# A change to a kernel

A Trainium2 kernel in Tile. Each change is traced through the code before it is run; then its result is given, and at the end why.

## The inputs

From the reference program:

~~~python
D_MODEL = 1024
BATCH = 1
SEQ = 128
DEPTH = 2
DEC_BATCH = 1
DEC_SEQ = 256
PAST_LEN = 128
GRID_W = 64
D_MIX = 1024
EPS = 1e-6
ROPE_THETA = 10000.0
NEG_INF = -1e30
N_MOD = 9
D_FF = 2816
QBLOCK = 128
H_A = 4
KV_A = 2
G_A = H_A // KV_A
HD_A = 64
WINDOW_A = 128
BLOCK_A = 128
H_B = 4
DK_B = 64
DV_B = 64
CHUNK_B = 16
H_C = 4
Q_LORA_C = 256
KV_LORA_C = 128
NOPE_C = 64
ROPE_C = 32
V_C = 64
POOL_WINDOWS = (2, 4, 8, 16)
POOL_GROUPS = 4
POOL_CH = 64
SPLIT_SIZES = (H_A * HD_A, KV_A * HD_A, KV_A * HD_A,
               H_B * DK_B, H_B * DV_B, H_B * DK_B, H_B * DK_B, H_B * DV_B,
               Q_LORA_C, KV_LORA_C, ROPE_C,
               POOL_GROUPS * POOL_CH)
SPLIT_POINTS = tuple(int(s) for s in np.cumsum(SPLIT_SIZES)[:-1])
D_IN = int(sum(SPLIT_SIZES))
kernel_name = "hybrid_prefix_diffusion_trunk_step"
~~~

The reference program's inputs, by name, type and shape:

~~~text
x_prompt: float32 [1, 128, 1024]
x_sample: float32 [1, 256, 1024]
c: float32 [1, 1024]
c_ctx: float32 [1024]
cache_attn_k: float32 [1, 2, 2, 128, 64]
cache_attn_v: float32 [1, 2, 2, 128, 64]
state_hgrn: float32 [1, 2, 2, 4, 64, 64]
cache_mla_ckv: float32 [1, 2, 128, 128]
cache_mla_krope: float32 [1, 2, 128, 32]
w_ada: float32 [2, 1024, 9216]
b_ada: float32 [2, 9216]
norm_sub: float32 [2, 3, 1024]
w_ffn_gate: float32 [2, 2, 1024, 2816]
w_ffn_up: float32 [2, 2, 1024, 2816]
w_ffn_down: float32 [2, 2, 2816, 1024]
w_in: float32 [2, 1024, 2464]
w_out: float32 [2, 1024, 1024]
attn_sink: float32 [2, 4]
hgrn_lb_logits: float32 [2, 2, 256]
hgrn_out_norm: float32 [2, 64]
mla_q_norm: float32 [2, 256]
mla_kv_norm: float32 [2, 128]
mla_w_uq: float32 [2, 256, 384]
mla_w_ukv: float32 [2, 128, 512]
pool_w: float32 [2, 4, 64, 64]
pool_scale: float32 [2, 256]
final_norm: float32 [1024]
~~~

## The kernel

This version passes the check below. Parts that the changes do not touch are left out, as marked.

~~~python
import numpy as np
import concourse.bass as bass
import concourse.tile as tile
from concourse import mybir
from concourse._compat import with_exitstack
F32 = mybir.dt.float32
F32R = mybir.dt.float32r
U8 = mybir.dt.uint8
AF = mybir.ActivationFunctionType
ALU = mybir.AluOpType
AX = mybir.AxisListType
PSUM = bass.MemoryType.PSUM
P = 128
D = 1024
KD = D // P
TP, TS = 128, 256
T = TP + TS
NL = 2
NF = 22
HF = NF // 2
EPS = 1e-6
NEG = -1e30
SIDE = [
    [("DVE", 0, 4, 7, 12), ("DVE", 0, 3, 13, 18), ("DVE", 0, 5, 19, 24), ("DVE", 0, 7, 25, 30), ("DVE", 0, 6, 31, 37),
     ("PE", 0, 2, 0, 9)],
    [("DVE", 0, 8, 2, 10), ("DVE", 1, 1, 11, 16), ("DVE", 1, 0, 17, 23), ("DVE", 1, 2, 24, 30), ("DVE", 1, 4, 31, 37)],
    [("DVE", 1, 3, 8, 13), ("DVE", 1, 7, 14, 19), ("DVE", 1, 6, 20, 26), ("DVE", 1, 5, 27, 34)],
    [("DVE", 1, 8, 1, 9)]]
BLOCKS = ("ff", "fb", "bg", "bq", "ckv", "cq", "aq", "akv", "dh", "bi")
HALVES = [(n, c) for n in BLOCKS for c in range(2)]
KR = ("ckv", 1)
WIDE = [h for h in HALVES if h != KR]
OUT_PARTS = ((4, 5, 6, 7), (2, 3, 0, 1))
LOGEXP = "natural_log_exp_and_others"
O1, O2 = 8, 8 + TP + 8
PADT = O2 + TS + 8
@with_exitstack
def trunk(ctx, tc, a):
    nc = tc.nc
    V, S, G, PE = nc.vector, nc.scalar, nc.gpsimd, nc.tensor
    const = ctx.enter_context(tc.tile_pool(name="const", bufs=1))
    sb = ctx.enter_context(tc.tile_pool(name="sb", bufs=1))
    ps = ctx.enter_context(tc.tile_pool(name="ps", bufs=1, space=PSUM))
    cnt = [0]
    def nm(s):
        cnt[0] += 1
        return f"{s}_{cnt[0]}"
    def dbank(s):
        return ps.tile([P, 512], F32, tag="d", name=nm(s), bufs=2)
    def bank(s):
        return ps.tile([P, 512], F32, tag="b", name=nm(s), bufs=2)
    def hbank(s):
        return ps.tile([P, 2, 512], F32, tag="hb", name=nm(s), bufs=1)
    def xbank(s):
        return ps.tile([P, 2, 512], F32, tag="xb", name=nm(s), bufs=1)
    NSLOT = {"H": 14, "M": 8, "S": 8}
    WIDTH = {"H": 2 * T, "M": 2 * T, "S": 512}
    def slot(grp, s, *shapes, dt=F32):
        t, o, out = sb.tile([P, WIDTH[grp]], dt, tag=grp, name=nm(s), bufs=NSLOT[grp]), 0, []
        for sh in shapes:
            n = int(np.prod(sh))
            v = t[:, o:o + n]
            if len(sh) == 2:
                v = v.rearrange("p (a b) -> p a b", a=sh[0])
            elif len(sh) == 3:
                v = v.rearrange("p (a b c) -> p a b c", a=sh[0], b=sh[1])
            out.append(v)
            o += n
        assert o <= WIDTH[grp], (s, o)
        return out if len(out) > 1 else out[0]
    def one(s, dt=F32):
        return sb.tile([P, T], dt, tag="one", name=nm(s), bufs=4)
    def tiny(grp, s, n):
        return sb.tile([P, 8], F32, tag="tiny" + grp, name=nm(s), bufs=7)[:, :n]
    def cload(name, shape):
        t = const.tile(list(shape), F32, tag="c_" + name, name="c_" + name)
        nc.sync.dma_start(out=t, in_=a[name])
        return t
    NX = T + 2
    hh = const.tile([P, KD, NX], F32R, tag="hh", name="hh")
    hl = const.tile([P, KD, NX], F32R, tag="hl", name="hl")
    cT = cload("cT", [P, KD, 2])
    cpad = const.tile([P, KD, 32], F32, tag="cpad", name="cpad")
    V.memset(cpad, 0.0)
    S.activation(cpad[:, :, 0:2], cT, AF.Silu)
    ones = const.tile([P, P], F32, tag="ones", name="ones")
    V.memset(ones, 1.0)
    epsb = const.tile([P, 1], F32, tag="epsb", name="epsb")
    V.memset(epsb, EPS)
    mods = [const.tile([P, 72, 2], F32, tag=f"mod{l}", name=f"mod{l}") for l in range(NL)]
    def load_w(src, s):
        t = sb.tile([P, 1024], F32, tag="raw", name=nm("raw" + s), bufs=5)
        n = src.shape[-1]
        nc.sync.dma_start(out=t[:, :n], in_=src)
        return t[:, :n]
    def ada_end(l, n, acc):
        row = sb.tile([P, 256], F32, tag="adarow", name=nm("adarow"), bufs=1)
        V.tensor_copy(row, acc[:, :256])
        tr = bank("adat")
        for j in range(2):
            PE.transpose(tr[:, j * P:(j + 1) * P], row[:, j * P:(j + 1) * P], ident)
        V.tensor_tensor(
            mods[l][:, n * 8:(n + 1) * 8, :].rearrange("p (g j) t -> p j g t", g=4),
            tr[:, :256].rearrange("p (j g t) -> p j g t", j=2, g=4)[:, :, :, 0:2],
            bada[:, l, n * 8:(n + 1) * 8].rearrange("p (g j) -> p j g", g=4).unsqueeze(3).to_broadcast([P, 2, 4, 2]),
            op=ALU.add)
    def ada_load(l, n, k):
        return load_w(a["w_ada"][l, k * P:(k + 1) * P, n * D:(n + 1) * D], "ada")
    def ada_pe(l, n):
        acc = bank("ada")
        for k in range(KD):
            t = ada_load(l, n, k)
            for g in range(4):
                PE.matmul(acc[32 * g:32 * g + 32, :256], cpad[:, k, :], t[:, g * 256:(g + 1) * 256],
                          start=(k == 0), stop=(k == KD - 1))
            yield
        ada_end(l, n, acc)
        yield
    requests = {}
    def requests_of():
        for v in range(2):
            for z in range(2):
                t = slot("S", "req", (512,))
                nc.sync.dma_start(out=t, in_=a["c"][v:v + 1, z * 512:(z + 1) * 512].to_broadcast([P, 512]))
                S.activation(t, t, AF.Silu)
                requests[v, z] = t
        yield
    def ada_dve(l, n):
        sums = sb.tile([P, KD, 2, 2], F32, tag="adasum", name=nm("adasum"), bufs=2)
        for k in range(KD):
            t = load_w(a["w_adaT"][l, n, k], "ada")
            for v in range(2):
                for z in range(2):
                    V.scalar_tensor_tensor(xbank("junk")[:, 0, :], t[:, z * 512:(z + 1) * 512], 1.0, requests[v, z],
                                           op0=ALU.mult, op1=ALU.mult, accum_out=sums[:, k, v, z:z + 1])
            if k == KD - 1:
                m = mods[l][:, n * 8:(n + 1) * 8, :]
                V.tensor_tensor(m, sums[:, :, :, 0], sums[:, :, :, 1], op=ALU.add)
                V.tensor_tensor(m, m, bada[:, l, n * 8:(n + 1) * 8].unsqueeze(2).to_broadcast([P, KD, 2]), op=ALU.add)
            yield
    def coef(l, s):
        m = mods[l]
        at = const.tile([P, KD, 2], F32, tag=f"A{l}{s}", name=f"A{l}{s}")
        V.scalar_tensor_tensor(
            at, m[:, (3 * s + 1) * 8:(3 * s + 2) * 8, :], 1.0,
            norms[:, l, s, :].unsqueeze(2).to_broadcast([P, KD, 2]), op0=ALU.add, op1=ALU.mult)
        return at, m[:, 3 * s * 8:(3 * s + 1) * 8, :]
    def gate(l, s):
        gt = const.tile([P, KD, 2], F32, tag=f"G{l}{s}", name=f"G{l}{s}")
        V.tensor_scalar(gt, mods[l][:, (3 * s + 2) * 8:(3 * s + 3) * 8, :], 1.0 if s == 1 else 0.5, None, op0=ALU.mult)
        return gt
    def split_w(raw, s):
        n = raw.shape[-1]
        hi = sb.tile([P, 1024], F32R, tag="hi", name=nm("hi" + s), bufs=5)[:, :n]
        lo = sb.tile([P, 1024], F32R, tag="lo", name=nm("lo" + s), bufs=4)[:, :n]
        S.activation(hi, raw, AF.Copy)
        V.tensor_tensor(lo, raw, hi, op=ALU.subtract)
        return hi, lo
    def weights(src, s):
        return split_w(load_w(src, s), s)
    def mm3(out, w, o, x, first, last):
        wh, wl = w[0][:, o:o + P], w[1][:, o:o + P]
        PE.matmul(out, wh, x[0], start=first, stop=False)
        PE.matmul(out, wh, x[1], start=False, stop=False)
        PE.matmul(out, wl, x[0], start=False, stop=last)
    def split_act(src, hi, lo):
        S.activation(hi, src, AF.Copy)
        V.tensor_tensor(lo, src, hi, op=ALU.subtract)
    def rstd_of(dst, acc, n):
        S.activation(dst, acc, AF.Ln, bias=epsb, scale=1.0 / n)
        S.activation(dst, dst, AF.Exp, scale=-0.5)
        return dst
    class Sumsq:
        def __init__(self, apart=0):
            self.n, self.apart = 0, apart
        def add(self, k):
            if self.n == 0:
                self.acc = one("ssq")
                S.activation(self.acc, x[k], AF.Square)
            else:
                sq = one("sq")
                S.activation(sq, x[k], AF.Square)
                if self.n < KD - self.apart:
                    (V if self.n == KD - 1 else G).tensor_tensor(self.acc, self.acc, sq, op=ALU.add)
                self.last = sq
            self.n += 1
        def end(self):
            b = bank("ms")
            PE.matmul(b[:, :T], ones, self.acc, start=True, stop=not self.apart)
            if self.apart:
                PE.matmul(b[:, :T], ones, self.last, start=False, stop=True)
            return rstd_of(sb.tile([P, T], F32, tag="rstd", name=nm("rstd"), bufs=1), b[:, :T], D)
    def log_exp():
        tc.keep_in_program_order(S.preload_act_table_set(LOGEXP))
    def act_table(f):
        tc.keep_in_program_order(S.preload_act_table(f))
    GROUPS = ((0, slice(0, TP)), (1, slice(TP, T)))
    def shift(bt):
        S.activation(hh[:, :, T:], bt, AF.Copy)
        V.tensor_tensor(hl[:, :, T:], bt, hh[:, :, T:], op=ALU.subtract)
    def scaled(k, at):
        for g, cs in GROUPS:
            S.activation(hh[:, k, cs], x[k][:, cs], AF.Copy, scale=at[:, k, g:g + 1])
            V.scalar_tensor_tensor(hl[:, k, cs], x[k][:, cs], at[:, k, g:g + 1], hh[:, k, cs],
                                   op0=ALU.mult, op1=ALU.subtract)
    def normed(dst, b, rstd, f, ps=slice(0, P)):
        sh = tiny("s", "sh", 2)
        V.tensor_copy(sh[ps], b[ps, T:NX])
        V.tensor_tensor(dst[ps], b[ps, :T], rstd[ps], op=ALU.mult)
        for g, cs in GROUPS:
            S.activation(dst[ps, cs], dst[ps, cs], f, bias=sh[ps, g:g + 1])
    def add_x(k, b, gt):
        for g, cs in GROUPS:
            V.scalar_tensor_tensor(x[k][:, cs], b[:, cs], gt[:, k, g:g + 1], x[k][:, cs], op0=ALU.mult, op1=ALU.add)
    def ffn(l, i, rstd, ab, nxt, side, hook=None):
        side = side()
        gt = None
        ssq = Sumsq(int(l == NL - 1 and i == 1))
        h = [None] * KD
        def hidden(k):
            t, xr = slot("M", "h", (2, T), dt=F32R), one("xr")
            at, bt = ab
            for g, cs in GROUPS:
                V.scalar_tensor_tensor(xr[:, cs], x[k][:, cs], at[:, k, g:g + 1], rstd[:, cs],
                                       op0=ALU.mult, op1=ALU.mult)
                S.activation(t[:, 0, cs], xr[:, cs], AF.Identity, bias=bt[:, k, g:g + 1])
                V.scalar_tensor_tensor(t[:, 1, cs], xr[:, cs], bt[:, k, g:g + 1], t[:, 0, cs],
                                       op0=ALU.add, op1=ALU.subtract)
            h[k] = (t[:, 0, :], t[:, 1, :])
        for half in range(2):
            act = []
            for fi in range(HF):
                f = half * HF + fi
                w = [weights(a["w_gu"][l, i, f, :, z * D:(z + 1) * D], "gu") for z in range(2)]
                bg, bu = dbank("g"), dbank("u")
                early = f < 4
                order = [(z, k) for z in range(2) for k in range(KD)]
                if f == 0:
                    order.sort(key=lambda zk: zk[1])
                for z, k in order:
                    mm3((bg, bu)[z][:, :NX if early else T], w[z], k * P,
                        (hh[:, k, :], hl[:, k, :]) if early else h[k], k == 0, k == KD - 1)
                g, u = one("g"), one("u")
                if early:
                    sh = tiny("s", "sh", 2)
                    normed(g, bg, rstd, AF.Silu)
                    V.tensor_copy(sh, bu[:, T:NX])
                    V.tensor_tensor(u, bu[:, :T], rstd, op=ALU.mult)
                    for q, cs in GROUPS:
                        V.scalar_tensor_tensor(u[:, cs], u[:, cs], sh[:, q:q + 1], g[:, cs], op0=ALU.add, op1=ALU.mult)
                    for k in range(f * KD // 4, (f + 1) * KD // 4):
                        hidden(k)
                else:
                    S.activation(g, bg[:, :T], AF.Silu)
                    V.tensor_tensor(u, g, bu[:, :T], op=ALU.mult)
                if fi % 2 == 0:
                    ah = slot("H", "ah", (2, T), dt=F32R)
                    al = slot("H", "al", (2, T), dt=F32R)
                act.append((ah[:, fi % 2, :], al[:, fi % 2, :]))
                split_act(u, *act[-1])
                if f == NF - 1:
                    log_exp()
                if hook and f == 2:
                    hook()
                side()
            if gt is None:
                gt = gate(l, 2 * i)
            for j in range(KD):
                b = dbank("dn")
                fi = 0
                for z, n in ((0, 6), (1, 5)):
                    src = a["w_dn"][l, i, half, j]
                    w = weights(src[:, :6 * P] if z == 0 else src[:, 6 * P:], "dn")
                    for o in range(n):
                        mm3(b[:, :T], w, o * P, act[fi], fi == 0, fi == HF - 1)
                        fi += 1
                add_x(j, b, gt)
                if half == 1:
                    nxt(j)
                    ssq.add(j)
                side()
        return ssq
    done = {}
    def wait(*keys):
        while any(k not in done for k in keys):
            yield None
    def run(streams):
        live = [[t0, i, g] for i, (t0, g) in enumerate(streams)]
        while live:
            live.sort(key=lambda e: e[:2])
            e = live[0]
            try:
                d = next(e[2])
            except StopIteration:
                live.pop(0)
                continue
            if d is None:
                later = [o[0] for o in live if o is not e]
                assert later, "streams wait for each other"
                e[0] = max(e[0], min(later)) + 0.01
            else:
                e[0] += d
    def attend(tg, q_of, k_of, v_of, scale, dst, sink=None):
        for blk in range(3):
            kts = [0] if blk == 0 else [1, 2, 3]
            nk = len(kts) * P
            sc = xbank("sc")
            for u in range(2):
                PE.matmul(sc[:, u, :nk], q_of(u, blk), k_of(u, blk), start=True, stop=True)
            if sink is not None and blk > 0:
                cs = slice(P, 2 * P) if blk == 1 else slice(0, P)
                V.tensor_tensor(sc[:, :, cs], sc[:, :, cs],
                                amask[:, blk - 1, :].unsqueeze(1).to_broadcast([P, 2, P]), op=ALU.add)
            mx, ng, sm = (tiny(tg, s, 2) for s in ("mx", "ng", "sm"))
            V.tensor_reduce(mx, sc[:, :, :nk], axis=AX.X, op=ALU.max)
            if sink is not None:
                V.scalar_tensor_tensor(ng, mx, -scale, nsink[:, sink[0], sink[1]], op0=ALU.mult, op1=ALU.min)
            else:
                V.tensor_scalar(ng, mx, -scale, None, op0=ALU.mult)
            p = slot("M", "p", (2, 3 * P))
            for u in range(2):
                S.activation(p[:, u, :nk], sc[:, u, :nk], AF.Exp, scale=scale, bias=ng[:, u:u + 1],
                             accum_out=sm[:, u:u + 1])
            if sink is not None:
                es = tiny(tg, "es", 2)
                V.tensor_tensor(es, ng, sinkb[:, sink[0], sink[1]], op=ALU.add)
# ... lines 327 to 329 left out
            for u in range(2):
                S.activation(p[:, u, :nk], p[:, u, :nk], AF.Copy, scale=sm[:, u:u + 1])
            yield 4.0
            pt = slot("M", "pt", (2, 3 * P))
            for u in range(2):
                tr = bank("tr")
                for i in range(len(kts)):
                    PE.transpose(tr[:, i * P:(i + 1) * P], p[:, u, i * P:(i + 1) * P], ident)
                S.activation(pt[:, u, :nk], tr[:, :nk], AF.Copy)
            bo = bank("po")
            for i, kt in enumerate(kts):
                for u in range(2):
                    PE.matmul(bo[64 * u:64 * u + 64, :P], v_of(u, kt), pt[:, u, i * P:(i + 1) * P],
                              start=(i == 0), stop=(i == len(kts) - 1))
            S.activation(dst(blk), bo[:, :P], AF.Copy)
            yield 2.5
    def mixers(l, rstd, gt, ab, nxt):
        at, bt = ab
        done.clear()
        res = {}
        mix = {}
        def put(name, v):
            done[name] = True
            res[name] = v
        HELD = [j for j in OUT_PARTS[0] if j in (0, 1, 6, 7)]
        def finish(j, src):
            if j in HELD:
                hi, lo = hh[:, j, :T], hl[:, j, :T]
            else:
                t = slot("M" if j in (4, 5) else "H", "mix", (2, T), dt=F32R)
                hi, lo = t[:, 0, :], t[:, 1, :]
            split_act(src, hi, lo)
            mix[j] = (hi, lo)
            done["mix", j] = True
        lw = sb.tile([P, 2048], F32, tag="lw", name=nm("lw"), bufs=1)
        nc.sync.dma_start(out=lw, in_=a["lw"][l])
        wuq = lw[:, :1024].rearrange("p (c h n) -> p c h n", c=2, h=4)
        wuk = lw[:, 1024:1280].rearrange("p (c n) -> p c n", c=2)
        wuv = lw[:, 1280:1536]
        wpl = lw[:, 1536:1792].rearrange("p (c n) -> p c n", c=2)
        wkr = lw[:, 1792:].rearrange("p (k n) -> p k n", k=KD)
        ssq = Sumsq()
        def narrow(b):
            w = sb.tile([P, 2, KD, 32], F32, tag="wkr", name=nm("wkr"), bufs=1)
            for q in range(2):
                V.tensor_tensor(w[:, q], wkr, at[:, :, q:q + 1].to_broadcast([P, KD, 32]), op=ALU.mult)
            for h in range(2):
                parts = [(w[:, q], lambda k, cs=cs: x[k][:, cs], cs) for q, cs in GROUPS]
                parts.append((wkr, lambda k: bt[:, k, :], slice(T, NX)))
                for n, (wt, xt, cs) in enumerate(parts):
                    for g in range(4):
                        k = 4 * h + g
                        PE.matmul(b[32 * g:32 * g + 32, cs], wt[:, k, :], xt(k), start=(h == 0 and n == 0),
                                  stop=(h == 1 and n == 2))
        def dense():
            for n, (name, c) in enumerate(HALVES):
                b = dbank("in")
                if (name, c) == KR:
                    narrow(b)
                else:
                    w = weights(a["w_in"][l, WIDE.index((name, c))], "in")
                    for k in range(KD):
                        mm3(b[:, :NX], w, k * P, (hh[:, k, :], hl[:, k, :]), k == 0, k == KD - 1)
                take[name](c, b)
                yield 4.0 if n < 6 else 1.5 if (name, c) == KR else 6.84
            done["in"] = True
            for ph, ks in enumerate(OUT_PARTS):
                for jj in range(4):
                    for z in range(2):
                        j = 2 * jj + z
                        w = weights(a["w_out"][l, ph, jj, :, z * 512:(z + 1) * 512], "out")
                        b = dbank("out")
                        for n, k in enumerate(ks):
                            yield from wait(("mix", k))
                            mm3(b[:, :T], w, n * P, mix[k], n == 0, n == 3)
                        add_x(j, b, gt)
                        if ph == 1:
                            nxt(j)
                            ssq.add(j)
                        yield 2.6
        F = [slot("H", "F", (2, T)) for _ in range(2)]
# ... lines 411 to 416 left out
        def take_f(d):
            def f(c, b):
                normed(F[c][:, d, :], b, rstd, AF.Sigmoid)
            return f
        def take_g(c, b):
            g, t, sh = gb[c][:, 0, :], one("g"), tiny("s", "sh", 2)
            V.tensor_copy(sh, b[:, T:NX])
            V.tensor_tensor(t, b[:, :T], rstd, op=ALU.mult)
            for q, cs in GROUPS:
                S.activation(g[:, cs], t[:, cs], AF.Sigmoid, bias=sh[:, q:q + 1])
                V.scalar_tensor_tensor(g[:, cs], t[:, cs], sh[:, q:q + 1], g[:, cs], op0=ALU.add, op1=ALU.mult)
            if c == 1:
                log_exp()
                put("F", True)
        def take_bq(c, b):
            normed(gb[c][:, 1, :], b, rstd, AF.Identity)
            put(("bq", c), True)
        def take_bi(c, b):
            t = one("bi")
            normed(t, b, rstd, AF.Identity)
            if c == 0:
                res["vn"] = slot("H", "vn", (3, 256))
            bt = bank("vn")
            for i in range(3):
                PE.transpose(bt[:, i * P:(i + 1) * P], t[:, i * P:(i + 1) * P], ident)
            S.activation(res["vn"][:, :, c * P:(c + 1) * P], bt[:, :T].rearrange("p (i v) -> p i v", i=3), AF.Copy)
            if c == 1:
                done["vn"] = True
        def take_aq(c, b):
            normed(qa[:, c, :], b, rstd, AF.Identity)
            put(("aq", c), True)
        def take_akv(c, b):
            if c == 0:
                normed(ka[:, :T], b, rstd, AF.Identity)
                put("ak", True)
            else:
                av = one("av")
                normed(av, b, rstd, AF.Identity)
                put("av", av)
        def take_dh(c, b):
            dh, sh = slot("S", "dh", (PADT,)), tiny("s", "sh", 2)
            G.memset(dh, 0.0)
            V.tensor_copy(sh, b[:, T:NX])
            for g, cs in GROUPS:
                d = dh[:, O1:O1 + TP] if g == 0 else dh[:, O2:O2 + TS]
                V.tensor_tensor(d, b[:, cs], rstd[:, cs], op=ALU.mult)
                S.activation(d, d, AF.Identity, bias=sh[:, g:g + 1])
            put(("dh", c), dh)
# ... lines 465 to 483 left out
        def take_cq(c, b):
            if c == 0:
                res["cq"] = slot("M", "cq", (2, T))
            normed(res["cq"][:, c, :], b, rstd, AF.Identity)
            if c == 1:
                done["cq"] = True
        take = {"ff": take_f(0), "fb": take_f(1), "bg": take_g, "aq": take_aq, "akv": take_akv, "bq": take_bq, "bi": take_bi,
                "dh": take_dh, "ckv": take_ckv, "cq": take_cq}
        def halves(t, m):
            v = t.rearrange("p (b z m) -> p b z m", z=2, m=m)
            return v[:, :, 0, :], v[:, :, 1, :]
        def flat(t):
            return t.rearrange("p a b -> p (a b)")
        A, B = slice(P, 2 * P), slice(2 * P, 3 * P)
        Pt, St = slice(0, P), slice(P, T)
        def hgrn(c):
# ... lines 500 to 514 left out
            kd, near = slot("H", "kd", (T,), (2, 96))
            def products(b2, qe, ke, n, flip, at):
                for t3 in range(3):
                    for u in range(2):
                        us = slice(64 * u, 64 * u + 64)
                        for g in range(P // n):
                            o = at(t3, g ^ flip)
                            ks, ts = (t3 * P + n * z for z in (g, g ^ flip))
                            PE.matmul(b2[n * g:n * g + n, u, o:o + n], ke[us, ks:ks + n], qe[us, ts:ts + n],
                                      start=True, stop=True)
# ... lines 525 to 655 left out
        def mla():
# ... lines 657 to 668 left out
            def keys(c):
# ... lines 670 to 677 left out
                vc = slot("S", "vc", (4, P))
                b = bank("vc")
                for kt in range(4):
                    PE.matmul(b[:, kt * P:(kt + 1) * P], ckv[:, kt * P:(kt + 1) * P], wuv[:, c * P:(c + 1) * P],
                              start=True, stop=True)
                S.activation(flat(vc), b, AF.Copy)
                return out, vc
            kv = keys(0)
# ... lines 686 to 688 left out
            so = slot("M", "so", (2, T))
            bm = bank("qm")
            for c in range(2):
                S.activation(so[:, c, :], cq[:, c, :], AF.Square)
# ... lines 693 to 699 left out
            for c in range(2):
# ... lines 701 to 705 left out
                for u in range(2):
                    b = bank("uq")
                    for cc in range(2):
                        PE.matmul(b[:, :T], wuq[:, cc, 2 * c + u, :], cq[:, cc, :], start=(cc == 0), stop=(cc == 1))
                    S.activation(qc[:, u, :], b[:, :T], AF.Copy)
                rt = slot("S", "rt", (2, TS))
                V.tensor_tensor(rt[kx], qc[ky, :, TP:], trigC[ky, :].unsqueeze(1).to_broadcast([32, 2, TS]), op=ALU.mult)
# ... lines 713 to 715 left out
                yield 3.0
                yield from attend("M", lambda u, blk: qc[:96, u, blk * P:(blk + 1) * P],
                                  lambda u, blk: kc[u][:96, 0:P] if blk == 0 else kc[u][:96, P:],
                                  lambda u, kt: vc[:, kt, u * 64:(u + 1) * 64],
                                  96 ** -0.5, lambda blk: qc[:, 0, blk * P:(blk + 1) * P])
                finish(4 + c, qc[:, 0, :])
        def swapped(dst):
            t = slot("S", "rr", (512,))[:, :TS]
            for z in range(4):
                G.dma_start(out=t[32 * z:32 * z + 32, :], in_=dst[32 * (z ^ 1):32 * (z ^ 1) + 32, TP:T])
            return t
        def rope(dst, t):
            V.tensor_tensor(t, t, sinA, op=ALU.mult)
            V.tensor_tensor(dst[:, TP:T], dst[:, TP:T], cosA, op=ALU.mult)
            V.tensor_tensor(dst[:, TP:T], dst[:, TP:T], t, op=ALU.add)
        def attention():
            ts = []
            for c in range(2):
                yield from wait(("aq", c))
                ts.append(swapped(qa[:, c, :]))
                yield 3.0
            for c in range(2):
                rope(qa[:, c, :], ts[c])
                yield 1.5
            yield from wait("ak")
            G.dma_start(out=a["o_k"][l], in_=ka[:, :TP])
            t = swapped(ka)
            yield 6.0
            rope(ka, t)
            yield 1.5
            yield from wait("av")
            bt = bank("vt")
            for i in range(3):
                PE.transpose(bt[:, i * P:(i + 1) * P], res["av"][:, i * P:(i + 1) * P], ident)
            S.activation(va[:, 0:3, :].rearrange("p i v -> p (i v)"), bt[:, :T], AF.Copy)
            G.dma_start(out=a["o_v"][l], in_=va[:, 0, :])
            yield 1.0
            for c in range(2):
                yield from attend("A", lambda u, blk: qa[64 * u:64 * u + 64, c, blk * P:(blk + 1) * P],
                                  lambda u, blk: ka[64 * u:64 * u + 64, 0:P] if blk == 0 else ka[64 * u:64 * u + 64, P:],
                                  lambda u, kt: va[:, kt, 64 * u:64 * u + 64],
                                  0.125, lambda blk: qa[:, c, blk * P:(blk + 1) * P],
                                  sink=(l, slice(2 * c, 2 * c + 2)))
            if 0 in HELD:
                yield from wait("in")
            for c in range(2):
                finish(c, qa[:, c, :])
        def pool(c):
            yield from wait(("dh", c))
            dh, d2, d3 = res["dh", c], slot("S", "d2", (PADT,)), slot("S", "d3", (PADT,))
            def win(dst, src, w, s):
                n0, n1 = w, PADT - w
                G.tensor_tensor(dst[:, n0:n1], src[:, n0 - s[0]:n1 - s[0]], src[:, n0 + s[1]:n1 + s[1]], op=ALU.add)
            def mean(t, u):
                us, ns = slice(64 * u, 64 * u + 64), slice(O1, O2 + TS)
                G.tensor_tensor(d2[us, ns], t[us, ns], invc[us, c, ns], op=ALU.mult)
                G.tensor_tensor(d2[us, ns], d2[us, ns], dh[us, ns], op=ALU.subtract)
            win(d2, dh, 1, (1, 0))
            win(d3, d2, 2, (1, 1))
            if c == 1:
                win(d2, d3, 4, (2, 2))
                win(d3, d2, 8, (4, 4))
            mean(d2, 0)
            mean(d3, 1)
            yield 8.0
            b = bank("pl")
            for o, n, r in ((O1, TP, 0), (O2, TS, TP)):
                PE.matmul(b[:, r:r + n], wpl[:, c, :], d2[:, o:o + n], start=True, stop=True)
            S.activation(dh[:, :T], b[:, :T], AF.Copy, scale=pscale[:, l, c:c + 1])
            yield from wait("in")
            finish(6 + c, dh[:, :T])
            yield 1.0
        run([(0.0, dense()), (0.0, hgrn(0)), (60.0, hgrn(1)), (0.0, attention()), (0.0, mla()),
             (0.0, pool(0)), (0.0, pool(1))])
        return ssq
    ident = cload("ident", [P, P])
    first = ada_pe(0, 1)
    for k in range(KD - 1):
        next(first)
    bada = cload("b_ada", [P, NL, 72])
    norms = cload("norm_sub", [P, NL, 3, KD])
    list(first)
    first = ada_pe(0, 0)
    x = []
    for k in range(KD):
        x.append(const.tile([P, T], F32, tag=f"x{k}", name=f"x{k}"))
        nc.sync.dma_start(out=x[k], in_=a["xT"][:, k, :])
        next(first)
    list(first)
    log_exp()
    at, bt = coef(0, 0)
    ssq = Sumsq()
    for k in range(KD):
        scaled(k, at)
        ssq.add(k)
    shift(bt)
    later = {}
    def load_later():
        for name, shape in (("final_norm", [P, KD]), ("blockones", [P, P]), ("krsum", [P, 64]), ("cosA", [P, TS]),
                            ("sinA", [P, TS]), ("trigC", [P, TS]), ("amask", [P, 2, P]),
                            ("invc", [P, 2, PADT]), ("sink", [P, NL, 4]), ("lb_logits", [P, NL, 4]),
                            ("hgrn_norm", [P, NL]), ("q_norm", [P, NL, 2]), ("kv_norm", [P, NL]),
                            ("pool_scale", [P, NL, 2])):
            later[name] = cload(name, shape)
        bm, t = const.tile([P, 512], U8, tag="bmask", name="bmask"), slot("S", "bmf", (512,))
        nc.sync.dma_start(out=t, in_=a["bmask"])
        V.tensor_copy(bm, t)
        later["bmask"] = bm
    def lower_bounds():
        lbl = later["lb_logits"]
        def small(s):
            return const.tile([P, NL, 4], F32, tag=s, name=s)
        lbe, lb, lbc, ns = (small(s) for s in ("lbe", "lb", "lbc", "nsink"))
        lbm = const.tile([P, 4], F32, tag="lbm", name="lbm")
        V.tensor_tensor(lbm, lbl[:, 0, :], lbl[:, 1, :], op=ALU.max)
        V.tensor_tensor(lbe, lbl, lbm.unsqueeze(1).to_broadcast([P, NL, 4]), op=ALU.subtract)
        S.activation(lbe, lbe, AF.Exp)
        V.tensor_tensor(lbm, lbe[:, 0, :], lbe[:, 1, :], op=ALU.add)
        V.reciprocal(lbm, lbm)
        V.tensor_tensor(lbe, lbe, lbm.unsqueeze(1).to_broadcast([P, NL, 4]), op=ALU.mult)
        V.tensor_tensor(lb[:, 0, :], lbe[:, 0, :], lbe[:, 0, :], op=ALU.subtract)
        V.tensor_tensor(lb[:, 1, :], lbe[:, 0, :], lbe[:, 1, :], op=ALU.add)
        V.tensor_tensor(lb[:, 1, :], lb[:, 1, :], lbe[:, 0, :], op=ALU.subtract)
        V.tensor_scalar(lbc, lb, -1.0, 1.0, op0=ALU.mult, op1=ALU.add)
        V.tensor_scalar(lb, lb, 2.0 ** -62, None, op0=ALU.max)
        V.tensor_scalar(ns, later["sink"], -1.0, None, op0=ALU.mult)
        later.update(lb=lb, lbc=lbc, nsink=ns)
    def side(units):
        places = [[] for _ in range(NF + 2 * KD)]
        for by, l, n, p0, p1 in units:
            g = (ada_pe if by == "PE" else ada_dve)(l, n)
            for k in range(KD):
                places[p0 + k * (p1 + 1 - p0) // KD].append(g)
            if by == "PE":
                places[p1 + 1].append(g)
        first = min([NF] + [u[3] for u in units if u[0] == "DVE"])
        places[max(first - 2, 0)].insert(0, requests_of())
        todo = iter(places)
        def f():
            for g in next(todo):
                next(g)
        return f
    coefs = {}
    def coefs_of(l, s):
        if (l, s) not in coefs:
            coefs[l, s] = coef(l, s)
        return coefs[l, s]
    def before(l, s):
        def f(j):
            if l < NL:
                at, bt = coefs_of(l, s)
                if j == 0:
                    shift(bt)
                scaled(j, at)
        return f
    rstd = ssq.end()
    act_table(AF.Silu)
    ssq = ffn(0, 0, rstd, (at, bt), before(0, 1), lambda: side(SIDE[0]), load_later)
    lower_bounds()
    fnorm, bones, krsum, cosA, sinA, trigC, amask, invc = (later[s] for s in (
        "final_norm", "blockones", "krsum", "cosA", "sinA", "trigC", "amask", "invc"))
    sinkb, hnorm, qnorm, kvnorm, pscale = (later[s] for s in ("sink", "hgrn_norm", "q_norm", "kv_norm", "pool_scale"))
    bmask, lb, lbc, nsink = (later[s] for s in ("bmask", "lb", "lbc", "nsink"))
    for l in range(NL):
        if l > 0:
            rstd = ssq.end()
            act_table(AF.Silu)
            ssq = ffn(l, 0, rstd, coefs_of(l, 0), before(l, 1), lambda: side(SIDE[2]))
        gt = gate(l, 1)
        rstd = ssq.end()
        act_table(AF.Sigmoid)
        ssq = mixers(l, rstd, gt, coefs_of(l, 1), before(l, 2))
        rstd = ssq.end()
        act_table(AF.Silu)
        ssq = ffn(l, 1, rstd, coefs_of(l, 2), before(l + 1, 0), lambda: side(SIDE[2 * l + 1]))
    rstd = ssq.end()
    for k in range(KD):
        if k % 2 == 0:
            y = slot("M", "y", (2, T))
        V.scalar_tensor_tensor(y[:, k % 2, :], x[k], fnorm[:, k:k + 1], rstd, op0=ALU.mult, op1=ALU.mult)
        if k % 2 == 1:
            nc.sync.dma_start(out=a["o_y"][:, k - 1:k + 1, :], in_=y)
_OUTS = {
    "o_y": (P, KD, T), "o_k": (NL, P, TP), "o_v": (NL, TP, P), "o_hgrn": (NL, 2, P, 2, 64),
    "o_ckv": (NL, P, TP), "o_kr": (NL, 32, TP),
}
def _swap_cols(w, n):
    return np.concatenate([w[..., n:], w[..., :n]], axis=-1)
def _tables():
    f32 = np.float32
    def angles(dim):
        n = dim // 4
        inv = f32(10000.0) ** (-np.arange(n, dtype=f32) / f32(n))
        t = np.arange(TS)
        return np.concatenate([(t // 64).astype(f32)[:, None] * inv, (t % 64).astype(f32)[:, None] * inv], axis=1)
    c = {}
    ang = angles(64).T
    c["cosA"] = np.tile(np.cos(ang), (4, 1))
    c["sinA"] = np.tile(np.concatenate([-np.sin(ang), np.sin(ang)]), (2, 1))
    ang = angles(32).T
    c["trigC"] = np.concatenate([np.zeros((64, TS)), np.tile(np.cos(ang), (2, 1)), -np.sin(ang), np.sin(ang)])
    i = np.arange(P)
    c["ident"] = np.eye(P)
    j = np.arange(32)
    c["krsum"] = np.concatenate([i[:, None] % 32 == j[None, :], i[:, None] % 32 == (j[None, :] ^ 16)], axis=1)
    c["blockones"] = (i[:, None] // 64 == i[None, :] // 64)
    c["amask"] = np.stack([np.where(i[None, :] <= i[:, None], 0, NEG), np.where(i[None, :] >= i[:, None], 0, NEG)], 1)
    inv = np.zeros((P, 2, PADT))
    for g, w in enumerate((2, 4, 8, 16)):
        for o, n in ((O1, TP), (O2, TS)):
            t = np.arange(n)
            cnt = np.clip(t - w // 2 + w, 0, n) - np.clip(t - w // 2, 0, n)
            inv[64 * (g % 2):64 * (g % 2) + 64, g // 2, o:o + n] = f32(1) / cnt.astype(f32)
    c["invc"] = inv
    c = {k: np.ascontiguousarray(v, dtype=f32) for k, v in c.items()}
    xr = i[:, None] % 32 ^ i[None, :32]
    near = [np.tile((xr >> n) == 1, (1, 3)) for n in range(1, 5)]
    own = (i[:, None] // 32 == i[None, :] // 32) & (i[:, None] != i[None, :])
    c["bmask"] = np.concatenate(near + [own], axis=1).astype(f32)
    return c
def _layout(x_prompt, x_sample, c, c_ctx, cache_attn_k, cache_attn_v, state_hgrn, cache_mla_ckv, cache_mla_krope,
            w_ada, b_ada, norm_sub, w_ffn_gate, w_ffn_up, w_ffn_down, w_in, w_out, attn_sink, hgrn_lb_logits,
            hgrn_out_norm, mla_q_norm, mla_kv_norm, mla_w_uq, mla_w_ukv, pool_w, pool_scale, final_norm):
    d = {}
    d["xT"] = np.concatenate([x_prompt[0], x_sample[0]]).reshape(T, KD, P).transpose(2, 1, 0)
    d["cT"] = np.stack([c_ctx, c[0]]).reshape(2, KD, P).transpose(2, 1, 0)
    d["w_ada"] = w_ada
    d["w_adaT"] = w_ada.reshape(NL, D, 9, KD, P).transpose(0, 2, 3, 4, 1)
    d["c"] = np.stack([c_ctx, c[0]])
    d["b_ada"] = b_ada.reshape(NL, 72, P).transpose(2, 0, 1)
    d["norm_sub"] = norm_sub.reshape(NL, 3, KD, P).transpose(3, 0, 1, 2)
    d["final_norm"] = final_norm.reshape(KD, P).T
    gu = np.stack([w_ffn_gate, w_ffn_up], axis=2).reshape(NL, 2, 2, KD, P, NF, P)
    d["w_gu"] = gu.transpose(0, 1, 5, 4, 2, 3, 6).reshape(NL, 2, NF, P, 2048)
    dn = w_ffn_down.reshape(NL, 2, 2, HF, P, KD, P)
    d["w_dn"] = dn.transpose(0, 1, 2, 5, 4, 3, 6).reshape(NL, 2, 2, KD, P, HF * P)
    sp = dict(zip(("aq", "ak", "av", "bq", "bi", "ff", "fb", "bg", "cq", "ckv", "ckr", "dh"),
                  np.split(w_in, np.cumsum([256, 128, 128, 256, 256, 256, 256, 256, 256, 128, 32])[:11], axis=2)))
    aq = sp["aq"].reshape(NL, D, 4, 64)[:, :, [0, 2, 1, 3]].reshape(NL, D, 256)
    w_kr = sp["ckr"].reshape(NL, KD, P, 32).transpose(0, 2, 1, 3).reshape(NL, P, KD * 32)
    def tr(*ws):
        w = np.concatenate(ws, axis=2).reshape(NL, KD, P, -1, P)
        return list(w.transpose(3, 0, 2, 1, 4).reshape(-1, NL, P, 1024))
    cols = {"ff": (sp["ff"],), "fb": (sp["fb"],), "bg": (sp["bg"],), "bq": (sp["bq"],), "aq": (aq,),
            "akv": (sp["ak"], sp["av"]), "ckv": (sp["ckv"],), "cq": (sp["cq"],), "dh": (sp["dh"],), "bi": (sp["bi"],)}
    cols = {n: tr(*ws) for n, ws in cols.items()}
    d["w_in"] = np.stack([cols[n][c] for n, c in WIDE], axis=1)
    wo = w_out.reshape(NL, 16, 64, D)
    wo = np.concatenate([wo[:, [0, 2, 1, 3]], wo[:, 4:]], axis=1).reshape(NL, KD, P, 4, 2, P)
    wo = wo.transpose(0, 3, 2, 4, 1, 5)
    d["w_out"] = np.stack([wo[:, :, :, :, list(ks)] for ks in OUT_PARTS], axis=1).reshape(NL, 2, 4, P, 1024)
    d["sink"] = np.broadcast_to(attn_sink[:, [0, 2, 1, 3]], (P, NL, 4))
    d["lb_logits"] = hgrn_lb_logits.reshape(NL, 2, 2, P).transpose(3, 0, 1, 2).reshape(P, NL, 4)
    d["hgrn_norm"] = np.concatenate([hgrn_out_norm, hgrn_out_norm], axis=1).T
    d["q_norm"] = mla_q_norm.reshape(NL, 2, P).transpose(2, 0, 1)
    d["kv_norm"] = mla_kv_norm.T
    uq = mla_w_uq.reshape(NL, 2, P, 4, 96)
    uq = np.concatenate([uq, _swap_cols(uq[..., 64:], 16)], axis=-1).transpose(0, 2, 1, 3, 4).reshape(NL, P, 1024)
    ukv = mla_w_ukv.reshape(NL, P, 4, 128)
    uk, uv = ukv[..., :64].reshape(NL, P, 256), ukv[..., 64:].reshape(NL, P, 256)
    pw = np.zeros((NL, 2, 2, 64, 2, 64), pool_w.dtype)
    for u in range(2):
        pw[:, :, u, :, u, :] = pool_w.reshape(NL, 2, 2, 64, 64)[:, :, u]
    d["lw"] = np.concatenate([uq, uk, uv, pw.reshape(NL, 2, P, P).transpose(0, 2, 1, 3).reshape(NL, P, 256), w_kr], axis=2)
    d["pool_scale"] = pool_scale.reshape(NL, 2, P).transpose(2, 0, 1)
    d["kcT"] = cache_attn_k[0].transpose(0, 1, 3, 2).reshape(NL, P, P)
# ... lines 982 to 990 left out
def kernel(**inputs):
# ... lines 992 to 997 left out
    for name, v in laid.items():
        v = np.ascontiguousarray(v)
        arrays["in_" + name] = v
        aps[name] = nc.dram_tensor("in_" + name, v.shape, mybir.dt.from_np(v.dtype), kind="ExternalInput").ap()
    for name, shape in _OUTS.items():
        aps[name] = nc.dram_tensor(name, shape, F32, kind="ExternalOutput").ap()
# ... lines 1004 to 1009 left out
    st = r["o_hgrn"].reshape(1, NL, 2, 2, 64, 2, 64).transpose(0, 1, 5, 2, 3, 4, 6).reshape(1, NL, 2, 4, 64, 64)
    ckv = r["o_ckv"].transpose(0, 2, 1)[None]
    kr = r["o_kr"].transpose(0, 2, 1)[None]
    out = (y[None, :TP], y[None, TP:], k, v, st, ckv, kr)
    return tuple(np.ascontiguousarray(o) for o in out)
~~~

## The check

Each version is built for the chip and then run in the instruction-level simulator with its race detector on. The run must end, and the outputs must be finite and agree with the reference within bounds. A version can fail by a data race, a semaphore race, a deadlock, NaN or inf, wrong values, a read of memory that it has not written, or a refusal by the build. The simulator fills memory that was never written with NaN and refuses most reads of bytes that still belong to an earlier tile. Tile gives a tile its slot at its first write; tiles of one tag take their slots in the order in which the code first writes them, while other ready work may be reordered; a deadlock over slots is found when the kernel is built.

## Change 1, to the kernel above

~~~diff
--- before.py
+++ after.py
@@ -22,10 +22,11 @@
 NEG = -1e30
 SIDE = [
     [("DVE", 0, 4, 7, 12), ("DVE", 0, 3, 13, 18), ("DVE", 0, 5, 19, 24), ("DVE", 0, 7, 25, 30), ("DVE", 0, 6, 31, 37),
-     ("PE", 0, 2, 0, 9)],
+     ("PE", 0, 2, 4, 11)],
     [("DVE", 0, 8, 2, 10), ("DVE", 1, 1, 11, 16), ("DVE", 1, 0, 17, 23), ("DVE", 1, 2, 24, 30), ("DVE", 1, 4, 31, 37)],
     [("DVE", 1, 3, 8, 13), ("DVE", 1, 7, 14, 19), ("DVE", 1, 6, 20, 26), ("DVE", 1, 5, 27, 34)],
     [("DVE", 1, 8, 1, 9)]]
+NB = 3
 BLOCKS = ("ff", "fb", "bg", "bq", "ckv", "cq", "aq", "akv", "dh", "bi")
 HALVES = [(n, c) for n in BLOCKS for c in range(2)]
 KR = ("ckv", 1)
@@ -212,7 +213,7 @@
     def add_x(k, b, gt):
         for g, cs in GROUPS:
             V.scalar_tensor_tensor(x[k][:, cs], b[:, cs], gt[:, k, g:g + 1], x[k][:, cs], op0=ALU.mult, op1=ALU.add)
-    def ffn(l, i, rstd, ab, nxt, side, hook=None):
+    def ffn(l, i, rstd, ab, nxt, side, hook=None, given=()):
         side = side()
         gt = None
         ssq = Sumsq(int(l == NL - 1 and i == 1))
@@ -231,10 +232,13 @@
             act = []
             for fi in range(HF):
                 f = half * HF + fi
-                w = [weights(a["w_gu"][l, i, f, :, z * D:(z + 1) * D], "gu") for z in range(2)]
-                bg, bu = dbank("g"), dbank("u")
-                early = f < 4
+                early = f < 4 + (len(given) > 0) * 2
                 order = [(z, k) for z in range(2) for k in range(KD)]
+                if f < len(given):
+                    (bg, bu), order = given[f], []
+                else:
+                    w = [weights(a["w_gu"][l, i, f, :, z * D:(z + 1) * D], "gu") for z in range(2)]
+                    bg, bu = dbank("g"), dbank("u")
                 if f == 0:
                     order.sort(key=lambda zk: zk[1])
                 for z, k in order:
@@ -248,8 +252,10 @@
                     V.tensor_tensor(u, bu[:, :T], rstd, op=ALU.mult)
                     for q, cs in GROUPS:
                         V.scalar_tensor_tensor(u[:, cs], u[:, cs], sh[:, q:q + 1], g[:, cs], op0=ALU.add, op1=ALU.mult)
-                    for k in range(f * KD // 4, (f + 1) * KD // 4):
-                        hidden(k)
+                    n = max(f - len(given), -1)
+                    for k in range(n * KD // 3, (n + 1) * KD // 3) if given else range(f * KD // 4, (f + 1) * KD // 4):
+                        if k >= 0:
+                            hidden(k)
                 else:
                     S.activation(g, bg[:, :T], AF.Silu)
                     V.tensor_tensor(u, g, bu[:, :T], op=ALU.mult)
@@ -260,7 +266,7 @@
                 split_act(u, *act[-1])
                 if f == NF - 1:
                     log_exp()
-                if hook and f == 2:
+                if hook and f == 6:
                     hook()
                 side()
             if gt is None:
@@ -788,27 +794,65 @@
         run([(0.0, dense()), (0.0, hgrn(0)), (60.0, hgrn(1)), (0.0, attention()), (0.0, mla()),
              (0.0, pool(0)), (0.0, pool(1))])
         return ssq
+    at, bt = const.tile([P, KD, 2], F32, tag="A00", name="A00"), mods[0][:, 0:8, :]
+    hb0, xb0 = hbank("first"), xbank("first")
+    given = [(dbank("g"), dbank("u")), (hb0[:, 0, :], hb0[:, 1, :]), (xb0[:, 0, :], xb0[:, 1, :])]
+    ssq = Sumsq()
+    x = [const.tile([P, T], F32, tag=f"x{k}", name=f"x{k}") for k in range(KD)]
+    parts, raws = {}, {}
+    def part_loads(k):
+        parts[k] = []
+        for h in range(4):
+            t = slot("H", "ada", (512,))
+            nc.sync.dma_start(out=t, in_=a["w_ada0"][k, h])
+            parts[k].append(t)
+        nc.sync.dma_start(out=x[k], in_=a["xT"][:, k, :])
+        raws[k] = load_w(a["w_gu0"][k], "gu")
+    def part_sums(k):
+        acc = bank("ada")
+        for h in range(2):
+            for g in range(4):
+                kk = 4 * h + g
+                t = parts[k][kk // 2]
+                tc.keep_in_program_order(PE.matmul(acc[32 * g:32 * g + 32, :256], cpad[:, kk, :],
+                                                   t[:, (kk % 2) * 256:(kk % 2 + 1) * 256], start=(h == 0), stop=(h == 1)))
+        row = slot("M", "row", (256,))
+        S.activation(row, acc[:, :256], AF.Copy)
+        parts[k] = row
+    def part_ends(k):
+        tr, row = bank("adat"), parts[k]
+        for z in range(2):
+            tc.keep_in_program_order(PE.transpose(tr[:, z * P:(z + 1) * P], row[:, z * P:(z + 1) * P], ident))
+        m = sb.tile([P, 2, 2], F32, tag="adam", name=nm("adam"), bufs=2)
+        V.tensor_reduce(m, tr[:, :256].rearrange("p (z g t) -> p z t g", z=2, g=4)[:, :, 0:2, :], axis=AX.X, op=ALU.add)
+        V.tensor_scalar(at[:, k, :], m[:, 0, :], bada1[:, k:k + 1], norms[:, 0, 0, k:k + 1], op0=ALU.add, op1=ALU.mult)
+        scaled(k, at)
+        V.tensor_scalar(bt[:, k, :], m[:, 1, :], bada[:, 0, k:k + 1], None, op0=ALU.add)
+        S.activation(hh[:, k, T:], bt[:, k, :], AF.Copy)
+        V.tensor_tensor(hl[:, k, T:], bt[:, k, :], hh[:, k, T:], op=ALU.subtract)
+    part_loads(0)
     ident = cload("ident", [P, P])
-    first = ada_pe(0, 1)
-    for k in range(KD - 1):
-        next(first)
     bada = cload("b_ada", [P, NL, 72])
     norms = cload("norm_sub", [P, NL, 3, KD])
-    list(first)
-    first = ada_pe(0, 0)
-    x = []
+    bada1 = const.tile([P, 8], F32, tag="bada1", name="bada1")
+    V.tensor_scalar(bada1, bada[:, 0, 8:16], 1.0, None, op0=ALU.add)
+    part_loads(1)
+    part_sums(0)
+    part_ends(0)
+    part_sums(1)
+    part_ends(1)
     for k in range(KD):
-        x.append(const.tile([P, T], F32, tag=f"x{k}", name=f"x{k}"))
-        nc.sync.dma_start(out=x[k], in_=a["xT"][:, k, :])
-        next(first)
-    list(first)
-    log_exp()
-    at, bt = coef(0, 0)
-    ssq = Sumsq()
-    for k in range(KD):
-        scaled(k, at)
+        if k + 2 < KD:
+            part_loads(k + 2)
+        w = split_w(raws[k], "gu")
         ssq.add(k)
-    shift(bt)
+        for f in range(NB):
+            for z in range(2):
+                mm3(given[f][z][:, :NX], w, (2 * f + z) * P, (hh[:, k, :], hl[:, k, :]), k == 0, k == KD - 1)
+            if f == 0 and k + 2 < KD:
+                part_sums(k + 2)
+            if f == 1 and k + 2 < KD:
+                part_ends(k + 2)
     later = {}
     def load_later():
         for name, shape in (("final_norm", [P, KD]), ("blockones", [P, P]), ("krsum", [P, 64]), ("cosA", [P, TS]),
@@ -868,9 +912,10 @@
                     shift(bt)
                 scaled(j, at)
         return f
+    log_exp()
     rstd = ssq.end()
     act_table(AF.Silu)
-    ssq = ffn(0, 0, rstd, (at, bt), before(0, 1), lambda: side(SIDE[0]), load_later)
+    ssq = ffn(0, 0, rstd, (at, bt), before(0, 1), lambda: side(SIDE[0]), load_later, given)
     lower_bounds()
     fnorm, bones, krsum, cosA, sinA, trigC, amask, invc = (later[s] for s in (
         "final_norm", "blockones", "krsum", "cosA", "sinA", "trigC", "amask", "invc"))
@@ -940,6 +985,8 @@
     d["xT"] = np.concatenate([x_prompt[0], x_sample[0]]).reshape(T, KD, P).transpose(2, 1, 0)
     d["cT"] = np.stack([c_ctx, c[0]]).reshape(2, KD, P).transpose(2, 1, 0)
     d["w_ada"] = w_ada
+    a0 = w_ada[0, :, :2 * D].reshape(4, 2, P, 2, KD, P)[:, :, :, ::-1]
+    d["w_ada0"] = a0.transpose(4, 0, 2, 1, 3, 5).reshape(KD, 4, P, 512)
     d["w_adaT"] = w_ada.reshape(NL, D, 9, KD, P).transpose(0, 2, 3, 4, 1)
     d["c"] = np.stack([c_ctx, c[0]])
     d["b_ada"] = b_ada.reshape(NL, 72, P).transpose(2, 0, 1)
@@ -947,6 +994,7 @@
     d["final_norm"] = final_norm.reshape(KD, P).T
     gu = np.stack([w_ffn_gate, w_ffn_up], axis=2).reshape(NL, 2, 2, KD, P, NF, P)
     d["w_gu"] = gu.transpose(0, 1, 5, 4, 2, 3, 6).reshape(NL, 2, NF, P, 2048)
+    d["w_gu0"] = gu[0, 0, :, :, :, :NB].transpose(1, 2, 3, 0, 4).reshape(KD, P, NB * 256)
     dn = w_ffn_down.reshape(NL, 2, 2, HF, P, KD, P)
     d["w_dn"] = dn.transpose(0, 1, 2, 5, 4, 3, 6).reshape(NL, 2, 2, KD, P, HF * P)
     sp = dict(zip(("aq", "ak", "av", "bq", "bi", "ff", "fb", "bg", "cq", "ckv", "ckr", "dh"),
~~~

### Trace

1. Hunks in order.
 - `SIDE[0]`: the PE unit (0, 2) moves from places 0..9 to 4..11. It touches a "b" bank, "raw", "adarow" and `mods[0][:, 16:24, :]`.
 - `NB = 3`.
 - `ffn`: new `given`. `early` reaches f < 6, weights are skipped for f < 3, `hidden` is respread, and the hook moves from f == 2 to f == 6.
 - Prologue: `ada_pe(0, 1)`, `ada_pe(0, 0)` and `coef(0, 0)` go. `part_loads`, `part_sums` and `part_ends` come, with tags "H", "M", "raw", "b" and "adam" and consts `A00` and `bada1`. Six accumulators sit in two "d" banks, "hb" and "xb".
 - `log_exp()` moves to just before `ssq.end()`, and `given` is passed.
 - `_layout`: new arrays `w_ada0` and `w_gu0`.

2. `w_ada0` layout. `w_ada[0, :, :2 * D]` is reshaped to (4, 2, P, 2, KD, P): row block 2h+j, partition p, chunk s, k, n. The reversal makes z=0 the scale chunk and z=1 the shift chunk. The transpose (4,0,2,1,3,5) gives [k, h, p, (j z n)] with 512 columns. `part_sums` picks `parts[k][kk // 2]` and columns `(kk % 2) * 256`. For kk=5 that is tile 2, columns 256..511, so rows and columns agree. Closed.

3. `part_sums` accumulation. Each g writes `acc[32 * g:32 * g + 32, :256]` with start at h=0 and stop at h=1. The Trainium skill's PSUM page says a first matmul clears bits per bank and written quadrant, so four open groups in four quadrants do not clear each other. `cpad[:, kk, :]` has 32 columns, so all 128 partitions are written before `S.activation(row, acc[:, :256], AF.Copy)`. Closed.

4. `part_ends`. `tr` holds column z*128 + 32g + t. The view `[:, :, 0:2, :]` is [P, 2, 2, 4], and its reduction over g gives `m` as [P, 2, 2]. Then `at` = (m0 + b + 1) * norm, as `coef` made it, and `bt` lands in `mods[0][:, k, :]`. The scalars are [P, 1] fp32 in SBUF. `bada1`, `bada` and `norms` are traced before `part_ends(0)`. `hh`/`hl` columns T: are written per k in place of `shift(bt)`. Closed.

5. `w_gu0`. `gu[0, 0, :, :, :, :NB]` is (z, k, p, f, n), and the transpose (1,2,3,0,4) gives k, p, (f z n), 768 columns. `mm3` offset (2f+z)*P ends at 640+128 = 768. `load_w` cuts to 768 of 1024. Closed.

6. Do slots suffice?
 - H: parts 0 and 1 hold 8 and part 2 makes 12 of 14. Part 3 reuses the four of part 0, whose readers, `part_sums(0)`, precede it in program order.
 - raw: at most three of 5 are live. M: one `row` at a time, nearly.
 - PSUM: d 2, b 2, hb 2 and xb 2 make 8 banks. The accumulators take d, hb and xb while `part_sums` and `part_ends` rotate through b.
 - `given[2]` is read at f=2. The first "junk" xbank write is at place 7, and f=3's `dbank` waits only for f=0's reads.
 No cycle shows. The added tags "adam" and `bada1` are tiny.

7. ACT tables. Prologue ACTIVATEs are Silu, Copy and Square. `log_exp()` now stands before the Ln of `rstd_of`, and `act_table(AF.Silu)` follows. The ordering wraps are kept. Closed.

8. `hidden` spread with three given.
 - f=0,1,2: n=-1, range(-3, 0), all skipped.
 - f=3: range(0, 2). f=4: range(2, 5). f=5: range(5, 8).
 - At f=6 `early` is false and all eight `h[k]` exist.
 For f < 3, `order` is empty and the banks come from `given`, so `w` is not used. Closed.

9. The hook at f == 6 runs `load_later`. Its names are first read by `lower_bounds()` after `ffn`. `requests_of` sits at place 7-2 = 5 and the DVE units start at 7. Closed.

10. The moved PE unit. In `side`, `places[p0 + k * (p1 + 1 - p0) // KD].append(g)` with p0=4, p1=11 gives 4 + k*8//8, places 4, 5, ..., 11. `places[p1 + 1].append(g)` puts the ninth `next` at place 12. That ninth `next` is what runs `ada_end(l, n, acc)`, the only writer of `mods[0][:, 16:24, :]`. Question: who reads those columns, and when?

11. Count the side calls. Half 0 runs fi=0..10 (HF = 11), each ending in `side()`, consuming places 0..10. Next comes `if gt is None: gt = gate(l, 2 * i)`, which for l=0, i=0 is `gate(0, 0)`. It reads `mods[l][:, (3 * s + 2) * 8:(3 * s + 3) * 8, :]` = `mods[0][:, 16:24, :]`. Only then does the j loop run: j=0 consumes place 11 (the eighth matmul set) and j=1 consumes place 12 (`ada_end`).

12. The same count on the old unit: 0 + k*10//8 = 0, 1, 2, 3, 5, 6, 7, 8, with the end at place 10. That is the call at fi=10, just before `gate`. The old schedule used the last legal place and the new one is two calls late.

13. Could another line fill columns 16:24 first? The prologue's `bt` is `mods[0][:, 0:8, :]` only. The DVE units of `SIDE[0]` are n = 4, 3, 5, 7, 6, columns 24..63. There is no memset of `mods`. `mods[0]` is a const tile, the only one of its tag, so no earlier tile's values lie there.

14. Could reordering rescue it? The `gate` read is traced before the `ada_end` write, so the dependency recorded is write after read: `ada_end` waits for `gate`. No schedule makes the read see the data. The tile has a slot already, through the `bt` writes of columns 0:8, so its slot is no obstacle. There is also no cycle, since `gate` waits on nothing that `ada_end` feeds.

15. Other late reads. `before(0, 1)` calls `coef(0, 1)` at half 1's j=0, after 11+8+11 = 30 places (0..29). The units for n=3 (places 13..18) and n=4 (7..12) have finished. `mods[0][:, 8:16, :]` is no longer written, but `coef(0, 0)` is gone and no printed line reads it. Closed.

16. Weighing. The prologue rewrite holds in layout, slots and ordering. The fault is in the one-line schedule edit: `gate(0, 0)` multiplies 16 values per partition by 0.5 from bytes nothing has written, on every schedule. The simulator holds NaN there, so it would otherwise spread through `add_x` into every x. The first event is the read of unwritten memory itself, with NaN as the nearest alternative label.

Verdict before the run: it reads memory that it has not written, or goes out of bounds (chance of passing: 3 in 100).

### Result

The version read memory that it had not written, or went out of bounds.

~~~text
RuntimeError: Attempt to read data for sbuf tensor mod0_75 (id: 12) accessed memory that's uninitialized
~~~

## Trying a fix

Steps 10 to 12 found it: `mod0_75` is `mods[0]`, whose columns 16:24 `gate(0, 0)` reads after place 10, while `ada_end` runs at place 12. The repair must end the PE unit at place 10; with `p1` = 9 the later start at 4 stays.

~~~diff
--- before.py
+++ after.py
@@ -23,5 +23,5 @@
 SIDE = [
     [("DVE", 0, 4, 7, 12), ("DVE", 0, 3, 13, 18), ("DVE", 0, 5, 19, 24), ("DVE", 0, 7, 25, 30), ("DVE", 0, 6, 31, 37),
-     ("PE", 0, 2, 4, 11)],
+     ("PE", 0, 2, 4, 9)],
     [("DVE", 0, 8, 2, 10), ("DVE", 1, 1, 11, 16), ("DVE", 1, 0, 17, 23), ("DVE", 1, 2, 24, 30), ("DVE", 1, 4, 31, 37)],
     [("DVE", 1, 3, 8, 13), ("DVE", 1, 7, 14, 19), ("DVE", 1, 6, 20, 26), ("DVE", 1, 5, 27, 34)],
~~~

The eight matmul sets fall at 4 + k*6//8, that is places 4, 4, 5, 6, 7, 7, 8, 9, and `ada_end` at place 10, the call just before `gate`. Two places now run two sets, but each set takes one "raw" tile of five and the unit holds one "b" bank of two, so no slot cycle follows. What remains is a second fault in the rewritten prologue, such as bank order or a race, that the first one hid. Chance of passing: 87 in 100.

The patched version passed the check.

The pass confirms that an end at place 10 precedes `gate(0, 0)`, and that the prologue hides no second fault from the check; the patched version was not run on a chip. The patch cures the fault. It gives up only the end of the later window: two places run two sets each. "The repair must end the PE unit at place 10" is too strict: an earlier end also precedes `gate`.

## Why change 1 failed

The rule is that a write supplies a read only if it is traced first. `gate` is traced ahead of `ada_end`, so Tile records a write after a read, and no schedule can supply the data. The rule comes from the traced order in the code, and the message agrees. The kernel before the change was protected by its window `0, 9`, which put `ada_end` in the last call before `gate`. A chip would be harmed: `gate` would scale whatever SBUF held, and `add_x` would carry it into every `x[k]` (not run).

The trace in hindsight. The forecast was right. Steps 10 to 14 decided it, and their counts recompute. Step 6 miscounts one thing: parts 0 to 2 fill 12 of 14 H slots, so part 3 needs only two of part 0's slots and not four, which leaves its conclusion standing. The pass of the patched version, which keeps the prologue rewrite and changes only the unit's end, settles for the check the doubts closed in steps 2 to 6, 8 and 9: layouts, slots, banks and the spread of `hidden`. No second fault was named or found.

To carry over. When a background unit in a hand-written schedule is moved, compute the place of its final write, here `p1 + 1`, and compare it with the number of `side()` calls traced before the first read of its result, here the 11 before `gate`; since places count from 0, the final write has to fall at place 10 or earlier.
